# A change to a kernel

A Trainium2 kernel in Tile. Each change is traced through the code before it is run; then its result is given, and at the end why.

## The inputs

From the reference program:

~~~python
D_MODEL = 1024
BATCH = 1
SEQ = 256
DEPTH = 1
HEAD_DIM = 64
N_BRANCH = 4
BRANCH_WIDTH = D_MODEL // 2
SWA_HEADS = BRANCH_WIDTH // HEAD_DIM
SWA_KV_HEADS = SWA_HEADS // 4
SWA_WINDOW = 128
SWA_BLOCK = 128
CONV_CH = BRANCH_WIDTH
CONV_WIDTH = 31
FOX_HEADS = BRANCH_WIDTH // HEAD_DIM
FOX_QBLOCK = 128
FOX_FGATE_BIAS = 3.0
MOBA_HEADS = BRANCH_WIDTH // HEAD_DIM
MOBA_BLOCK = 256
MOBA_TOPK = 3
MOBA_QCHUNK = 128
D_FF = 2816
FFN_CONV_WIDTH = 3
REL_BUCKETS = 32
REL_MAX_DIST = 128
N_BIAS_HEADS = SWA_HEADS + MOBA_HEADS
EPS = 1e-6
NEG = -1e30
IN_SIZES = (
    SWA_HEADS * HEAD_DIM, SWA_KV_HEADS * HEAD_DIM, SWA_KV_HEADS * HEAD_DIM,
    2 * CONV_CH,
    FOX_HEADS * HEAD_DIM, FOX_HEADS * HEAD_DIM, FOX_HEADS * HEAD_DIM, FOX_HEADS,
    MOBA_HEADS * HEAD_DIM, MOBA_HEADS * HEAD_DIM, MOBA_HEADS * HEAD_DIM,
    N_BRANCH * D_MODEL,
)
D_IN = sum(IN_SIZES)
IN_SPLITS = tuple(int(s) for s in np.cumsum(IN_SIZES)[:-1])
CHUNK = 64
Q_BLOCK = 128
X_HEADS = 4
def setup_inputs(seed=0):
    out = dict(first_inputs(seed))
    for name, value in second_inputs(seed + 1).items():
        if name != "x":
            out[name + "_2"] = value
    return out
def setup_inputs(seed=0):
    import zlib
    import numpy as np
    out = dict(_drawn_inputs(seed))
    spreads = {}
    factors = {'sinks': 3.907,
     'lambda_k2_2': 3.256,
     'xattn_norm_g_2': 5.12,
     'mem_norm_g_2': 5.295,
     'b_gu_2': 47.185,
     'b_down_2': 54.216,
     'final_norm_g_2': 7.928,
     'ffn_norm_g_2': 6.332,
     'b_router_2': 8.0}
    for name, (base, spread) in spreads.items():
        noise = np.random.default_rng([zlib.crc32(name.encode()), seed]).standard_normal(out[name].shape)
        drawn = base * np.exp(spread * noise) if base else spread * noise
        out[name] = __import__('jax').numpy.asarray(drawn.astype(out[name].dtype))
    for name, factor in factors.items():
        out[name] = (out[name] * factor).astype(out[name].dtype)
    return out
~~~

## The kernel

This version passes the check below. Parts that the changes do not touch are left out, as marked.

~~~python
import math
from contextlib import ExitStack, contextmanager
import numpy as np
import concourse.bass as bass
import concourse.tile as tile
from concourse import mybir
from concourse._compat import with_exitstack
from concourse.masks import make_identity
F32 = mybir.dt.float32
F32R = mybir.dt.float32r
BF16 = mybir.dt.bfloat16
I32 = mybir.dt.int32
U32 = mybir.dt.uint32
AF = mybir.ActivationFunctionType
ALU = mybir.AluOpType
AX = mybir.AxisListType
PSUM = bass.MemoryType.PSUM
NEG = -1e30
P = 128
T = 256
D = 1024
DFF = 2816
NFC = DFF // P
NE = 32
# ... lines 25 to 31 stand in the diff
    large = 16 + (np.log(np.maximum(d, 1) / 16) / math.log(8) * 16).astype(np.int64)
    b = np.where(d < 16, d, np.minimum(large, 31))
    return [int(np.argmax(b == i)) for i in range(32)] + [T]
@with_exitstack
def kernel_body(ctx: ExitStack, tc: tile.TileContext, A, out, probe=None, stop=None):
    nc = tc.nc
    V, S, G, PE = nc.vector, nc.scalar, nc.gpsimd, nc.tensor
    ld = nc.sync.dma_start
    ldc = nc.sync.dma_start
    def stopped(n):
        return stop is not None and stop == n
    def pr(name, ap):
        if probe and name in probe:
            ld(probe[name], ap)
    last = {}
    def mark():
        return dict(last)
    @contextmanager
    def behind(m):
        with ExitStack() as es:
            for ins in m.values():
                es.enter_context(tc.issue_after(ins.ins))
            yield
    const = ctx.enter_context(tc.tile_pool(name="const", reuse_waits="tile", bufs=1))
    rawp = ctx.enter_context(tc.tile_pool(name="raw", reuse_waits="tile", bufs=NRAW))
    rawx = ctx.enter_context(tc.tile_pool(name="raw_x", reuse_waits="tile", bufs=SLOTS.count("x")))
    bs_ = ctx.enter_context(ExitStack())
    splitp = bs_.enter_context(tc.tile_pool(name="split", reuse_waits="tile", bufs=3))
    be = ctx.enter_context(ExitStack())
    pn = be.enter_context(tc.tile_pool(name="pn", reuse_waits="tile", bufs=1))
    b0 = ctx.enter_context(ExitStack())
    small = b0.enter_context(tc.tile_pool(name="small0", reuse_waits="tile", bufs=2))
    pst = {}
    def psum_phase(name, **tags):
        if "es" in pst:
            pst["es"].close()
        pst["es"] = ctx.enter_context(ExitStack())
        pst["pool"] = pst["es"].enter_context(tc.tile_pool(name=f"ps_{name}", reuse_waits="tile", bufs=1, space=PSUM))
        pst["tags"] = tags
    def ps(name, tag="mm"):
        return pst["pool"].tile([P, 512], F32, tag=tag, name=name, bufs=pst["tags"][tag])
    psum_phase("b1", mm=3, sc=2, tr=2, y=1)
# ... lines 74 to 76 left out
    G.memset(nhalf, -0.5)
    cmask = small.tile([P, T], F32, name="cmask", bufs=1)
    G.memset(cmask, 0.0)
    G.affine_select(out=cmask[:, P:], in_=cmask[:, P:], pattern=[[-1, P]], compare_op=ALU.is_ge,
# ... lines 81 to 83 left out
    G.memset(tri, 1.0)
    G.affine_select(out=tri[:, :P], in_=tri[:, :P], pattern=[[1, P]], compare_op=ALU.is_ge,
                    fill=0.0, base=0, channel_multiplier=-1)
    def warm(n, tag):
        pw = ps(f"warm{rawc[0]}", tag)
        rawc[0] += 1
        for _ in range(n):
            PE.matmul(pw[:, :P], nhalf[:, 0:1].to_broadcast([P, P]), nhalf[:, 0:1].to_broadcast([P, P]),
# ... lines 92 to 94 left out
    x_t = const.tile([P, 2, D], F32, name="x_t")
    for b in range(2):
        ld(x_t[:, b, :], A["x"][0, b * P:(b + 1) * P, :])
# ... lines 98 to 131 left out
    def raw_tile(shape, pieces):
        rawc[0] += 1
        t = rawp.tile(shape, F32, tag="raw", name=f"raw{rawc[0]}")
        for dst, src in pieces(t):
            last["R"] = ld(dst, src)
# ... lines 137 to 139 left out
    def split(src, shape, eng=None):
        rawc[0] += 1
        hi = splitp.tile(shape, F32R, tag="wh", name=f"wh{rawc[0]}")
        lo = splitp.tile(shape, F32R, tag="wl", name=f"wl{rawc[0]}")
        S.copy(hi, src)
        last["lo"] = (eng or V).tensor_sub(lo, src, hi.bitcast(F32))
        return hi, lo
    def mm3_f(o, w, act, nk, first=True, last=True):
        (wh, wl), (ah, al) = w, act
        for k in range(nk):
            PE.matmul(o, wh[:, k, :], ah[:, k, :], start=first and k == 0, stop=False)
            PE.matmul(o, wh[:, k, :], al[:, k, :], start=False, stop=False)
            PE.matmul(o, wl[:, k, :], ah[:, k, :], start=False, stop=last and k == nk - 1)
    def mm3_t(o, act, k, w, j, first, last):
# ... lines 154 to 156 left out
        PE.matmul(o, al[:, k, :], wh[:, j, :], start=False, stop=last)
    def hilo(hi, lo, src, scale=None):
        if scale is None:
            S.copy(hi, src)
            r = V.tensor_sub(lo, src, hi.bitcast(F32))
        else:
            S.activation(hi, src, AF.Copy if isinstance(scale, float) else AF.Identity, scale=scale)
            r = V.scalar_tensor_tensor(lo, src, scale, hi.bitcast(F32), op0=ALU.mult, op1=ALU.subtract)
# ... lines 165 to 194 left out
    def rstd_of(ss, n, eps, w=1):
        r = small.tile([P, w], F32, tag="rstd", name=f"rstd{rawc[0]}", bufs=4)
        rawc[0] += 1
        V.tensor_scalar(r, ss, 1.0 / n, eps, op0=ALU.mult, op1=ALU.add)
        G.tensor_tensor(r, r, nhalf[:, :w], op=ALU.pow)
        return r
    def sums(name):
        return small.tile([P, 2, 2], F32, tag="ss", name=f"{name}_ss", bufs=2)
    def sq(ss, junk, src, h, b, eng=None):
        if eng is V:
            V.scalar_tensor_tensor(junk, src, 1.0 / D, src, op0=ALU.mult, op1=ALU.mult, accum_out=ss[:, h, b:b + 1])
        else:
            S.activation(junk, src, AF.Square, scale=1.0 / 32, accum_out=ss[:, h, b:b + 1])
    def half(h):
        return slice(h * 512, (h + 1) * 512)
    def rstd2(ss, eps, r):
        V.scalar_tensor_tensor(r, ss[:, 0, :], eps, ss[:, 1, :], op0=ALU.add, op1=ALU.add)
        G.tensor_tensor(r, r, nhalf[:, :2], op=ALU.pow)
        return r
    def small_r(name):
        return small.tile([P, 2], F32, tag="rs2", name=f"{name}_r", bufs=2)
    def scaled(xs, src, r):
        for h in range(2):
            for b in range(2):
                V.tensor_scalar(xs[:, b, half(h)], src[:, b, half(h)], r[:, b:b + 1], None, op0=ALU.mult)
# ... lines 220 to 228 left out
    def to_f(dst, src, g, name, part=(0, 1, 2, 3), pstag="tr"):
        for c2 in part:
            pt = turn(src, c2, name, pstag)
            for i in range(2):
                c = 2 * c2 + i
                r = hilo(dst[0][:, c, :], dst[1][:, c, :], pt[:, i * T:(i + 1) * T], scale=g[:, c:c + 1])
        return r
    b1 = b0
    p1 = b1.enter_context(tc.tile_pool(name="b1", reuse_waits="tile", bufs=1))
    w_in = A["w_in"][0]
    xs = pn.tile([P, 2, D], F32, tag="xs", name="h1_xs", bufs=1)
    ss = sums("h1")
    for b in range(2):
        for h in range(2):
            sq(ss, xs[:, b, half(h)], x_t[:, b, half(h)], h, b, V if h else S)
    scaled(xs, x_t, rstd2(ss, 1e-6, small_r("h1")))
    hact = f_pair(pn, "h1")
    h1_last = {"V": to_f(hact, xs, vec["ln1"], "h1")}
# ... lines 247 to 249 left out
    def rel_bias():
        frev = p1.tile([16, NJ], F32, tag="xln", name="frev")
        starts = bucket_starts()
        for b in range(32):
            j0, j1 = T - starts[b + 1], T - starts[b]
            G.tensor_copy(frev[:, j0:j1], rbt[:, b:b + 1].to_broadcast([16, j1 - j0]))
        G.memset(frev[:, T:], NEG)
        G.memset(frev[0:8, 0:P], NEG)
        return frev
    def scr_steps():
        with behind({"R": last["R"]}):
            ld(scr1, frev)
        yield
        with behind({"R": last["R"]}):
            ld(scr, scr1.unsqueeze(1).to_broadcast([16, P, NJ]))
        yield
    def toeplitz(name, h0):
        t = pn.tile([P, 8, T], F32, tag="t8", name=name, bufs=2)
        with behind({"R": last["R"]}):
# ... lines 269 to 273 left out
    G.memset(hconv[:, :, 0:30], 0.0)
    def taps(c, on_v):
        def first():
            (V if on_v else G).tensor_scalar(convo[:, c, :], hconv[:, c, 0:T], vec["conv_w"][:, c:c + 1],
                                             vec["conv_b"][:, c:c + 1], op0=ALU.mult, op1=ALU.add)
        yield first
        for k in range(1, 31):
            def tap(k=k):
                w = vec["conv_w"][:, k * 4 + c:k * 4 + c + 1]
                if on_v:
                    V.scalar_tensor_tensor(convo[:, c, :], hconv[:, c, k:k + T], w, convo[:, c, :],
                                           op0=ALU.mult, op1=ALU.add)
                else:
                    if not prod:
                        prod.append(p1.tile([P, T + 272], F32, tag="xln", name="prod"))
                    G.tensor_scalar(prod[0][:, :T], hconv[:, c, k:k + T], w, 0.0, op0=ALU.mult, op1=ALU.add)
                    G.tensor_add(convo[:, c, :], convo[:, c, :], prod[0][:, :T])
# ... lines 291 to 301 left out
    def ub_chunks():
        nonlocal frev, scr_step
        for c in range(0, 4, 1):
# ... lines 305 to 307 left out
            ua = split(t[:, :, 0, :], [P, 8, P], None if c else G)
            pa = ps(f"ub_a{c}")
            mm3_f(pa[:, :T], ua, hact, 8)
            ug = split(t[:, :, 1, :], [P, 8, P], None if c else G)
            if c == 0:
                with behind({"lo": last["lo"]}):
# ... lines 314 to 318 left out
            S.activation(th, pg[:, :T], AF.Tanh, scale=0.5)
            V.scalar_tensor_tensor(hconv[:, c, 30:], th, 1.0, pa[:, :T], op0=ALU.add, op1=ALU.mult)
# ... lines 321 to 334 left out
    for g0, g1 in ((0, 388), (388, 774), (774, 1160)):
        n = g1 - g0
        po = [ps(f"tg{g0}_{b}") for b in range(2)]
        for k0 in range(0, 8, 4):
            def pieces(t):
                r = []
                for d0, w, s0 in tcols:
                    a, b = max(d0, g0), min(d0 + w, g1)
                    if a < b:
                        src = w_in[k0 * P:(k0 + 4) * P, s0 + a - d0:s0 + b - d0]
                        r.append((t[:, :, a - g0:b - g0], src.rearrange("(k p) c -> p k c", p=P)))
# ... lines 346 to 359 left out
        for b in range(2):
            for a, z in ((g0, min(NA, g1)), (max(g0, NA), g1)):
                if a < z:
                    S.copy(vcols(b, a, z - a), po[b][:, a - g0:z - g0])
    def qk_group(name, col0, n, scale_n):
        t = pn.tile([P, n, T], F32, tag="k8", name=name, bufs=2)
        for c, u in enumerate(f_units(w_in, col0, n)):
            po = ps(f"{name}{c}")
            mm3_f(po[:, :T], u, hact, 8)
            S.activation(t[:, c, :], po[:, :T], AF.Copy, scale=0.125 if c < scale_n else 1.0)
            fill(4)
        return t
    def swa_qk():
        t = pn.tile([P, 5, T], F32, tag="k8", name="swaqk", bufs=2)
        tr = [raw_tile([P, 8, 2, P], lambda t_: [
            (t_[:, :, 0, :], kview(w_in, slice(h * P, (h + 1) * P))),
            (t_[:, :, 1, :], kview(w_in, slice((h + 2) * P, (h + 3) * P)))]) for h in range(2)]
        for c in range(4):
# ... lines 378 to 382 left out
            S.activation(t[:, c, :], po[:, :T], AF.Copy, scale=0.125)
            fill(4)
        for u in f_units(w_in, 512, 1):
            po = ps("swak")
            mm3_f(po[:, :T], u, hact, 8)
            S.copy(t[:, 4, :], po[:, :T])
            fill(4)
        return t
    def attention(name, qk, kchunk, vcol, bias, sink=None, extra=None, cq=None):
        yh = p1.tile([P, 4, T], F32R, tag="yh", name=f"{name}_yh", bufs=3)
        yl = p1.tile([P, 4, T], F32R, tag="yl", name=f"{name}_yl", bufs=3)
        for p in range(4):
# ... lines 395 to 397 left out
            for b in (1, 0):
                n = (b + 1) * P
                sc = [ps(f"{name}s{p}{b}{j}", "sc") for j in range(2)]
                for j in range(2):
                    PE.matmul(sc[j][:, :n], qk[j * 64:(j + 1) * 64, p, b * P:(b + 1) * P],
                              qk[j * 64:(j + 1) * 64, kchunk(p), 0:n], start=True, stop=extra is None)
                for j in range(2):
                    if extra is not None:
# ... lines 406 to 408 left out
                    V.tensor_tensor_reduce(out=nl[:, :n], in0=sc[j][:, :n], in1=bias(p, j)[:, T - n:],
                                           scale=-1.0, scalar=sink[0](p, j) if sink else 3.0e38,
                                           op0=ALU.add, op1=ALU.min, accum_out=nm[:, i:i + 1])
                    eb = nm[:, i:i + 1]
                    if cq is not None:
# ... lines 414 to 418 left out
                    S.activation(pm[:, :n], nl[:, :n], AF.Exp, bias=eb, scale=-1.0,
                                 accum_out=den[:, i:i + 1])
                    pt_[j, b] = pm
            if sink is not None:
# ... lines 423 to 429 left out
            for j in range(2):
# ... lines 431 to 439 left out
                S.copy(pts, ptr[:, :384])
# ... lines 441 to 460 left out
    v5 = load_vecs("v5", [("attn", r128(A["attn_norm_g_2"]), 8), ("xattn", r128(A["xattn_norm_g_2"]), 8),
# ... lines 462 to 464 left out
                     ("last", A["final_norm_g_2"].rearrange("(c p) -> c p", p=P), 8)])
# ... lines 466 to 473 left out
    V.tensor_scalar(ab, ab, 1.0, None, op0=ALU.add)
    S.activation(lg, ab, AF.Ln)
    V.tensor_scalar(y0, y0, 0.0, None, op0=ALU.min)
# ... lines 477 to 486 left out
    G.memset(nlr, 0.0)
    G.memset(pick, 0.0)
    for q in range(3):
        rows_ = slice(32 * q, 32 * q + 8)
        G.tensor_copy(pick[rows_, :], ident[rows_, rows_])
        for b in range(2):
            G.tensor_copy(nlr[:, b, rows_], nlf[:, b * 8:(b + 1) * 8])
# ... lines 494 to 504 left out
    def fox_extra(sc, p, j, b):
        h = 2 * p + j
        n = (b + 1) * P
        PE.matmul(sc[:, :n], pick[:72, h:h + 1].to_broadcast([72, P]), crow[:72, :n], start=False, stop=True)
# ... lines 509 to 515 left out
    merged = pn.tile([P, 8, T], F32, tag="xs", name="merged", bufs=1)
    def gate_proj(n, y, first):
        gu = f_units(w_in, 4872 + n * D, 8)
        wb = A["w_br"][0, n]
        for d2 in range(4):
            cols = slice(d2 * T, (d2 + 1) * T)
            for i in range(2):
# ... lines 523 to 527 left out
                S.activation(tg, pg[:, :T], AF.Tanh, scale=0.5, bias=vec["b_gate"][:, n * 8 + d:n * 8 + d + 1])
# ... lines 529 to 540 left out
                if first:
                    V.scalar_tensor_tensor(merged[:, d, :], tg, 1.0, pp[:, :T], op0=ALU.add, op1=ALU.mult)
                else:
                    V.scalar_tensor_tensor(tg, tg, 1.0, pp[:, :T], op0=ALU.add, op1=ALU.mult)
                    G.tensor_add(merged[:, d, :], merged[:, d, :], tg)
# ... lines 546 to 559 left out
    for b in range(2):
# ... lines 561 to 565 left out
        V.bn_stats(out=bs, in_=pt)
        V.bn_aggr(out=mv, in_=bs)
        r = rstd_of(mv[:, 1:2], 1.0, 1e-6)
        V.tensor_scalar(xln[:, b, :], pt, mv[:, 0:1], r, op0=ALU.subtract, op1=ALU.mult)
    yb = (p1.tile([P, 4, T], F32R, tag="yh", name="yb_h", bufs=3),
          p1.tile([P, 4, T], F32R, tag="yl", name="yb_l", bufs=3))
    for c in range(4):
# ... lines 573 to 576 left out
        S.activation(hb, pt[:, :T], AF.Identity, scale=vec["cln_g"][:, c:c + 1], bias=vec["cln_b"][:, c:c + 1])
        th = small.tile([P, T], F32, tag="th", name=f"clth{c}")
        S.activation(th, hb, AF.Tanh)
        V.scalar_tensor_tensor(hb, th, 1.0, hb, op0=ALU.add, op1=ALU.mult)
# ... lines 581 to 583 left out
    mem_t = p1.tile([P, 2, D], F32, tag="memt", name="mem_t")
    for b in range(2):
        ld(mem_t[:, b, :], A["mem_2"][0, b * P:(b + 1) * P, :])
    mj = p1.tile([P, D], F32, tag="convo", name="mj")
    ss = sums("hm")
    for b in range(2):
        for h in range(2):
            sq(ss, mj[:, half(h)], mem_t[:, b, half(h)], h, b, V if h else S)
# ... lines 592 to 595 left out
    mv_ = pn.tile([P, 2, D], F32, tag="k8", name="mv_", bufs=2)
    wkv = A["w_ckv_2"][0]
    def mem_k_units():
        for c, u in enumerate(f_units(wkv, 0, 8)):
            po = ps(f"mk{c}")
            mm3_f(po[:, :T], u, hm, 8)
            S.copy(mk[:, c, :], po[:, :T])
            yield
    def mem_v(h):
        return dense_steps(hm, wkv, D + h * 512, 512, 8,
                           lambda b, po: S.copy(mv_[:, b, h * 512:(h + 1) * 512], po))
# ... lines 607 to 609 left out
    def go(g, n=99):
        for _ in range(n):
            if next(g, g) is g:
# ... lines 613 to 618 left out
    for c in range(8):
        hilo(mg[0][:, c, :], mg[1][:, c, :], merged[:, c, :], scale=0.5)
    def add_x(h, ss, junk=None):
        def f(b, po):
            V.tensor_add(x_t[:, b, half(h)], po, x_t[:, b, half(h)])
            sq(ss, ps(f"jk{rawc[0]}", "y") if junk is None else junk[:, b, half(h)], x_t[:, b, half(h)], h, b)
        return f
    xs = pn.tile([P, 2, D], F32, tag="xs", name="h2_xs", bufs=1)
    ss = sums("h2")
    for h in range(2):
        dense_t(mg, A["w_out"][0], h * 512, 512, 8, add_x(h, ss, xs))
    scaled(xs, x_t, rstd2(ss, 1e-6, small_r("h2")))
    pr("xm", x_t)
# ... lines 632 to 638 left out
    small = b2.enter_context(tc.tile_pool(name="small2", reuse_waits="tile", bufs=2))
    h2 = f_pair(pn, "h2")
    to_f(h2, xs, vec["ln2"], "h2", pstag="da")
    go(mem_v(0))
    gb = p2.tile([P, D], F32, name="fg")
    ldc(gb, A["final_g"].unsqueeze(0).broadcast_to([P, D]))
    gb_2 = p2.tile([P, D], F32, name="fg2")
# ... lines 646 to 652 left out
    def rotary_and_lambda():
# ... lines 654 to 665 left out
        for nm, quarter in (("sin", 0.0), ("cos", 0.25)):
            kk = p2.tile([P, 2, 8], F32, name=f"rk_{nm}")
            rr = const.tile([P, 2, 8], F32, name=f"rr_{nm}")
            V.tensor_scalar(kk, ang, 1.0 / (2 * math.pi), quarter, op0=ALU.mult, op1=ALU.add)
            V.tensor_scalar(kk, kk, MAGIC, None, op0=ALU.add)
            V.tensor_scalar(kk, kk, MAGIC, None, op0=ALU.subtract)
            V.scalar_tensor_tensor(rr, kk, -C1, ang, op0=ALU.mult, op1=ALU.add)
            V.scalar_tensor_tensor(rr, kk, -C2, rr, op0=ALU.mult, op1=ALU.add)
            V.scalar_tensor_tensor(rr, kk, -C3, rr, op0=ALU.mult, op1=ALU.add)
            V.tensor_scalar(rr, rr, quarter * 2 * math.pi, 3.1415925, op0=ALU.add, op1=ALU.min)
            V.tensor_scalar(rr, rr, -3.1415925, None, op0=ALU.max)
            S.activation(rr, rr, AF.Sin)
            sc_.append(rr)
# ... lines 679 to 684 left out
        V.tensor_scalar(ls[:, 2:3], ls[:, 2:3], LAM_INIT, None, op0=ALU.subtract)
# ... lines 686 to 688 left out
    iota_s = const.tile([P, CAP], F32, name="iota_s")
# ... lines 690 to 692 left out
    def expert_constants():
        ld(wr, A["w_router_2"][0].rearrange("(k p) e -> p k e", p=P))
        ld(brt, A["b_router_2"].broadcast_to([P, NE]))
        G.iota(iota_e, pattern=[[1, NE]], base=0, channel_multiplier=0, allow_small_or_imprecise_dtypes=True)
        G.iota(iota_s, pattern=[[1, CAP]], base=1, channel_multiplier=0, allow_small_or_imprecise_dtypes=True)
# ... lines 698 to 702 left out
        bg_raw = p2.tile([NE, 2 * D], F32, name="bg_raw")
# ... lines 704 to 711 left out
    def ff_conv(u, cc, name):
# ... lines 713 to 715 left out
        last["S"] = S.activation(o, po[:, :T], AF.Identity, scale=vec["fw2"][:, cc:cc + 1],
                                 bias=vec["fb"][:, cc:cc + 1])
        for tap, sh in (("fw1", 1), ("fw0", 2)):
            last["V"] = V.scalar_tensor_tensor(o[:, sh:], po[:, :T - sh], vec[tap][:, cc:cc + 1], o[:, sh:],
                                               op0=ALU.mult, op1=ALU.add)
        return o
    def ff_down(c, act, wd):
        for h in range(2):
            for b in range(2):
                mm3_t(dacc[h][b], (act[0][:, :, b * P:(b + 1) * P], act[1][:, :, b * P:(b + 1) * P]), 0,
                      (wd[0][:, :, h * 512:(h + 1) * 512], wd[1][:, :, h * 512:(h + 1) * 512]), 0,
                      c == 0, c == NFC - 1)
    prev = None
    for c in range(NFC):
# ... lines 730 to 739 left out
        if c == 16:
            with behind(mark()):
                G.tensor_mul(gb_2, gb, gb)
# ... lines 743 to 746 left out
        V.scalar_tensor_tensor(g, th, 1.0, g, op0=ALU.add, op1=ALU.mult)
        last["G"] = G.tensor_mul(g, g, v)
        act = tuple(p2.tile([P, 1, T], F32R, tag=f"fa{q}", name=f"fa{q}{c}", bufs=3) for q in "hl")
        hilo(act[0][:, 0, :], act[1][:, 0, :], g)
        if c % 2 == 0:
            rd_ = raw_tile([P, 2, D], lambda t: [
# ... lines 753 to 755 left out
        prev = (c, act, split(rd_[:, c % 2:c % 2 + 1, :], [P, 1, D]))
# ... lines 757 to 759 left out
    xs = pn.tile([P, 2, D], F32, tag="xs", name="h3_xs", bufs=1)
# ... lines 761 to 763 left out
    for h in range(2):
        for b in range(2):
            V.tensor_add(x_t[:, b, half(h)], dacc[h][b], x_t[:, b, half(h)])
            sq(ss, xs[:, b, half(h)], x_t[:, b, half(h)], h, b)
    psum_phase("b3", mm=3, sc=2, tr=2, y=1)
    h3 = f_pair(pn, "h3")
    lo_end = to_f(h3, x_t, vec["fgattn"], "h3", pstag="sc")
    go(units, 1)
    with behind({"V": lo_end}):
        for h in range(2):
            for b in range(2):
                V.scalar_tensor_tensor(xs[:, b, half(h)], xs[:, b, half(h)], 1.0, gb_2[:, half(h)], op0=ALU.mult,
                                       op1=ALU.mult, accum_out=s2[:, h, b:b + 1])
    r1 = small_r("r1")
    V.scalar_tensor_tensor(r1, ss[:, 0, :], 1e-6, ss[:, 1, :], op0=ALU.add, op1=ALU.add)
    V.scalar_tensor_tensor(s2[:, 2, :], r1, 1e-5, s2[:, 0, :], op0=ALU.mult, op1=ALU.add)
    V.tensor_add(r12, s2[:, 2, :], s2[:, 1, :])
    G.tensor_tensor(r12, r12, nhalf[:, :2], op=ALU.pow)
    G.tensor_tensor(r1, r1, nhalf[:, :2], op=ALU.pow)
    for b in range(2):
        V.scalar_tensor_tensor(x_t[:, b, :], x_t[:, b, :], r1[:, b:b + 1], gb, op0=ALU.mult, op1=ALU.mult)
    pr("x1", x_t)
# ... lines 786 to 790 left out
    small = b3.enter_context(tc.tile_pool(name="small3", reuse_waits="tile", bufs=2))
# ... lines 792 to 797 left out
    G.memset(pa[:, :, 0:HP], 0.0)
    def pool_units():
# ... lines 800 to 805 left out
        S.copy(rall, pr_[:, :T])
# ... lines 807 to 811 left out
    qkt = pn.tile([P, 2, 16, 64], F32, tag="xs", name="qkt")
    qkT = p3.tile([P, 2, 4, T], F32, name="qkT")
    def turn_qk(w):
        for c2 in range(2):
# ... lines 816 to 821 left out
            S.activation(qkT[:, w, c2 * 2:c2 * 2 + 2, :].rearrange("p a t -> p (a t)"), pt, AF.Copy,
                         scale=0.125 if w == 0 else 1.0)
    def ev_qk(w):
        def ev(b, po):
            S.activation(qkt[:, b, w * 8:(w + 1) * 8, :].rearrange("p a d -> p (a d)"), po, AF.Copy,
                         scale=r12[:, b:b + 1])
            x1 = qkt[:, b, w * 8:(w + 1) * 8, 0:8]
            x2 = qkt[:, b, w * 8:(w + 1) * 8, 8:16]
            cb = cost[:, b, :].unsqueeze(1).to_broadcast([P, 8, 8])
            sb = sint[:, b, :].unsqueeze(1).to_broadcast([P, 8, 8])
# ... lines 832 to 846 left out
    vdd = dense_steps(h3, w2, 1536, 512, 8,
                      lambda b, po: S.activation(vd_[:, b, :], po, AF.Copy, scale=r12[:, b:b + 1]))
# ... lines 849 to 852 left out
    G.memset(dmask, 0.0)
    G.memset(dmask[0:64, P + 64:], NEG)
    mix = {}
    def softmax_rows(sc, n, mask, nm, den, name):
        nl = small.tile([P, T], F32, tag="nl", name=f"{name}nl", bufs=3)
        V.tensor_tensor_reduce(out=nl[:, :n], in0=sc, in1=mask, scale=-1.0, scalar=3.0e38,
                               op0=ALU.add, op1=ALU.min, accum_out=nm)
        pm = small.tile([P, T], F32, tag="pm", name=f"{name}pm", bufs=8)
        S.activation(pm[:, :n], nl[:, :n], AF.Exp, bias=nm, scale=-1.0, accum_out=den)
        return pm
    hd = [dict() for _ in range(4)]
    def d_scores(h):
# ... lines 865 to 880 left out
        for b in (1, 0):
# ... lines 882 to 884 left out
            V.scalar_tensor_tensor(p0[:, :n], p1_[:, :n], rd[:, 2 + b:3 + b], p0[:, :n], op0=ALU.mult,
                                   op1=ALU.add)
        hd[h]["p"] = pms
    def d_turn(h):
# ... lines 889 to 894 left out
        S.copy(pts, ptr[:, :384])
# ... lines 896 to 912 left out
    def d_out(h):
# ... lines 914 to 916 left out
        hilo(mix[0][:, 4 + h, :], mix[1][:, 4 + h, :], pt[:, :T], scale=vec["subln"])
    def pool_windows():
        ramp = small.tile([P, HP], F32, name="ramp", bufs=1)
        G.iota(ramp, pattern=[[1, HP]], base=1, channel_multiplier=0, allow_small_or_imprecise_dtypes=True)
        icnt = small.tile([P, 4, HP], F32, name="icnt", bufs=1)
        for g_ in range(4):
            V.tensor_scalar(icnt[:, g_, :], ramp, float(2 << g_), None, op0=ALU.min)
# ... lines 924 to 926 left out
        for g_ in range(4):
            sh = 1 << g_
            lo_ += sh
            V.tensor_add(dst[:, g_:, lo_:], src[:, g_:, lo_:], src[:, g_:, lo_ - sh:L - sh])
            V.scalar_tensor_tensor(pm_[:, g_, :], dst[:, g_, HP:], 1.0 / (2 << g_), pa[:, g_, HP:],
                                   op0=ALU.mult, op1=ALU.subtract)
            V.tensor_mul(icnt[:, g_, :], dst[:, g_, HP:2 * HP], icnt[:, g_, :])
            V.tensor_sub(pm_[:, g_, 0:HP], icnt[:, g_, :], pa[:, g_, HP:2 * HP])
            src, dst, other = dst, other, dst
    def pool_out():
        wp_raw = raw_tile([P, 4, P], lambda t: [(t, A["w_pool_2"][0].rearrange("g c d -> c g d"))])
        wp = split(wp_raw, [P, 4, P])
        for g_ in range(4):
            ah = small.tile([P, 1, T], F32R, tag="pah", name=f"pah{g_}")
            al = small.tile([P, 1, T], F32R, tag="pal", name=f"pal{g_}")
            hilo(ah[:, 0, :], al[:, 0, :], pm_[:, g_, :])
            po = ps(f"pp{g_}")
            mm3_f(po[:, :T], (wp[0][:, g_:g_ + 1, :], wp[1][:, g_:g_ + 1, :]), (ah, al), 1)
            hilo(mix[0][:, g_, :], mix[1][:, g_, :], po[:, :T], scale=vec["pscale"][:, g_:g_ + 1])
# ... lines 946 to 978 left out
    xs = pn.tile([P, 2, D], F32, tag="xs", name="h4_xs", bufs=1)
    ss = sums("h4")
    dense_t(mix, A["w_out_2"][0], 0, 512, 8, add_x(0, ss, xs))
    wo = dense_steps(mix, A["w_out_2"][0], 512, 512, 8, add_x(1, ss, xs))
    go(wo, 3)
    h4 = f_pair(pn, "h4", ("t8", "t8"), 2)
    to_f(h4, x_t, vec["xattn"], "h4", part=(0, 1))
    go(wo)
    r4 = rstd2(ss, 1e-5, const.tile([P, 2], F32, name="r4"))
    pr("x2", x_t)
# ... lines 989 to 993 left out
    small = b4.enter_context(tc.tile_pool(name="small4", reuse_waits="tile", bufs=2))
# ... lines 995 to 997 left out
    def cq_ev(c, po):
        S.activation(cq_[:, c, :], po[:, :T], AF.Copy, scale=1.0 / 16)
# ... lines 1000 to 1006 left out
    for c, u, po in first:
        mm3_f(po[:, :T], part_k(u, 0, 4), part_k(h4, 0, 4), 4, last=False)
    to_f(h4, x_t, vec["xattn"], "h4", part=(2, 3))
# ... lines 1010 to 1012 left out
    def c_scores(h):
# ... lines 1014 to 1016 left out
        for b in range(2):
# ... lines 1018 to 1024 left out
            S.activation(pm, sc[:, :T], AF.Exp, bias=nm[:, 2 + b:3 + b], scale=r4[:, b:b + 1],
# ... lines 1026 to 1028 left out
            pms.append(pm)
        hd[h]["p"] = pms
    def c_turn(h):
# ... lines 1032 to 1036 left out
        S.copy(pts, ptr)
# ... lines 1038 to 1063 left out
    c_values(2)
    c_turn(3)
    go(wo, 2)
    c_values(3)
    go(wo)
    wo = dense_steps(co, A["w_co_2"][0], 512, 512, 8, add_x(1, ss))
    go(wo, 3)
    hT = pn.tile([P, 8, T], F32, tag="xs", name="hT", bufs=1)
    def router_turn(part):
        for c2 in part:
            pt = turn(x_t, c2, "mt", "tr")
            for i in range(2):
                c = 2 * c2 + i
                if i == 0:
                    S.activation(hT[:, c, :], pt[:, i * T:(i + 1) * T], AF.Copy, scale=vec["ffn"][:, c:c + 1])
                else:
                    V.tensor_scalar(hT[:, c, :], pt[:, i * T:(i + 1) * T], vec["ffn"][:, c:c + 1], None,
                                    op0=ALU.mult)
    router_turn((0, 1))
    go(wo)
    router_turn((2, 3))
    pr("x3", x_t)
    lps = ps("lps", "y")
    for k in range(8):
        PE.matmul(lps[(k % 4) * NE:(k % 4 + 1) * NE, :T], wr[:, k, :], hT[:, k, :], start=k < 4, stop=k >= 4,
                  tile_position=(0, (k % 4) * NE))
    lsb = splitp.tile([P, T], F32, tag="wl", name="lsb")
    S.copy(lsb, lps[:, :T])
    lp2 = ps("lp2", "sc")
    for b in range(2):
        PE.matmul(lp2[:, b * NE:(b + 1) * NE], lsb[:, b * P:(b + 1) * P], ident4, start=True, stop=True)
    rm = rstd2(ss, 1e-5, const.tile([P, 2], F32, name="rm"))
    lg = const.tile([P, 2, NE], F32, name="lg_")
    for b in range(2):
        last["V"] = V.scalar_tensor_tensor(lg[:, b, :], lp2[:, b * NE:(b + 1) * NE], rm[:, b:b + 1], brt,
                                           op0=ALU.mult, op1=ALU.add)
    b4.close()
    if stopped("cross"):
        return
    be.close()
    bs_.close()
    psum_phase("moe", mm=3, sc=2, tr=2, y=1)
# ... lines 1106 to 1124 stand in the diff
    st_ = small.tile([P, 2, 8], F32, tag="st_", name="st_", bufs=1)
    for b in range(2):
        V.max(out=t8[:, b, :], in_=lg[:, b, :])
    V.tensor_scalar(st_[:, :, 4:5], t8[:, :, 0:1], -1.0, None, op0=ALU.mult)
    for b in range(2):
        V.max_index(i8[:, b, :], t8[:, b, :], lg[:, b, :])
# ... lines 1131 to 1137 stand in the diff
        V.tensor_tensor(oh[:, b], iota_e.unsqueeze(2).to_broadcast([P, NE, TOPK]),
                        fi[:, b, :].unsqueeze(1).to_broadcast([P, NE, TOPK]), op=ALU.is_equal)
    with nc.allow_low_precision(reason="0 or 1"):
        V.tensor_reduce(out=selb, in_=oh, axis=AX.X, op=ALU.add)
    pos_ps = ps("pos_ps", "y")
    PE.matmul(pos_ps[:, 0:NE], stri[:, :P], selb[:, 0, :], start=True, stop=True)
    PE.matmul(pos_ps[:, NE:2 * NE], stri[:, P:], selb[:, 0, :], start=True, stop=False)
    PE.matmul(pos_ps[:, NE:2 * NE], stri[:, :P], selb[:, 1, :], start=False, stop=True)
    pos1 = mp.tile([P, 2, NE], F32, name="pos1")
    V.scalar_tensor_tensor(pos1.rearrange("p b e -> p (b e)"), pos_ps[:, :2 * NE], 1.0,
                           selb.rearrange("p b e -> p (b e)"), op0=ALU.add, op1=ALU.mult)
    def gates():
        V.reciprocal(st_[:, :, 6:7], st_[:, :, 5:6])
        for b in range(2):
            V.tensor_scalar(st_[:, b, 0:TOPK], st_[:, b, 0:TOPK], st_[:, b, 6:7], None, op0=ALU.mult)
            V.tensor_tensor(oh[:, b], oh[:, b], st_[:, b, 0:TOPK].unsqueeze(1).to_broadcast([P, NE, TOPK]),
                            op=ALU.mult)
        V.tensor_reduce(out=gate, in_=oh, axis=AX.X, op=ALU.add)
        V.tensor_scalar(gateh, gate, 0.5, None, op0=ALU.mult)
    gateh = mp.tile([P, 2, NE], F32, name="gateh")
    cnt_i = mp.tile([P, NE + 1], I32, name="cnt_i")
    def counts():
        cnt_ps = ps("cnt_ps", "y")
        PE.matmul(cnt_ps[:, 0:NE], stri[:, P:], selb[:, 0, :], start=True, stop=False)
        PE.matmul(cnt_ps[:, 0:NE], stri[:, P:], selb[:, 1, :], start=False, stop=True)
        cmax = small.tile([P, 1], F32, tag="cmax", name="cmax", bufs=1)
        V.tensor_copy(cnt_i[:, 0:NE], cnt_ps[:, 0:NE])
        V.reduce_max(out=cmax, in_=cnt_ps[:, 0:NE], axis=AX.X)
        V.tensor_copy(cnt_i[:, NE:NE + 1], cmax)
    def add_b_down():
        bd_raw = small.tile([NE, D], F32, tag="gs", name="bd_raw", bufs=1)
        ldc(bd_raw, A["b_down_2"][0])
        gT = small.tile([NE, T], F32, tag="sgT", name="gT", bufs=1)
        pt = ps("gT_ps", "tr")
        for b in range(2):
            PE.transpose(pt[:NE, b * P:(b + 1) * P], gate[:, b, :], ident)
        V.tensor_copy(gT, pt[:NE, :T])
        for b in range(2):
            for h in range(2):
                po = ps(f"bd{b}{h}", "sc")
                sl = slice(h * 512, (h + 1) * 512)
                PE.matmul(po, gT[:, b * P:(b + 1) * P], bd_raw[:, sl], start=True, stop=True)
# ... lines 1180 to 1194 stand in the diff
        if xg is None:
            xg = small.tile([P, 8, n * CAP], F32, tag="xg", name=f"xg{name}", bufs=1)
# ... lines 1197 to 1206 stand in the diff
    slot = [0]
    def slot_tile():
        rawc[0] += 1
        pool = slots[SLOTS[slot[0] % len(SLOTS)]]
# ... lines 1211 to 1217 stand in the diff
            last["D"] = ld(t, src)
    def gu_piece(src, k, t):
        in_turn(t, src[k * P:(k + 1) * P, :])
        return t
    def dn_piece(src, k, t):
        t = t.rearrange("p (k c) -> p k c", k=2)
        in_turn(t, src[2 * k * P:(2 * k + 2) * P, :].rearrange("(k p) c -> p k c", p=P))
        return t
    def load_gu(src):
        return [gu_piece(src, k, slot_tile()) for k in range(8)].__getitem__
    def load_dn(src, halves=False):
        w = [dn_piece(src, k, slot_tile()) for k in range(4 - halves)]
        if halves:
            t = slot_tile().rearrange("p (k c) -> p k c", k=2)
            for i in range(2):
                ld(t[:, i, :], src[(6 + i) * P:(7 + i) * P, :])
            w.append(t)
        return w.__getitem__
    def gu_product(wt, xg, col, name, chunk=None):
        pgu = [ps(f"gu{name}_{n}") for n in range(2)]
        if chunk:
            chunk(0)
        for k in range(8):
            if chunk and k < 7:
                chunk(k + 1)
            w = wt(k)
            for n in range(2):
                for cg in range(2):
                    PE.matmul(pgu[n][cg * CAP:(cg + 1) * CAP, :], xg[:, k, col:col + CAP],
                              w[:, cg * D + n * 512:cg * D + (n + 1) * 512], start=k == 0, stop=k == 7)
        return pgu
    def gu_out(pgu, name):
        gs = small.tile([P, D], F32, tag="gs", name=f"gs{name}", bufs=1)
        for n in range(2):
            S.copy(gs[:, n * 512:(n + 1) * 512], pgu[n])
        return gs
    def swiglu(gs, bcol, name, into=None):
        pts = []
        for h in range(2):
            pt = ps(f"gt{name}_{h}", "tr")
# ... lines 1258 to 1269 stand in the diff
                            bcol[:, 8 + 4 * h:12 + 4 * h].unsqueeze(2).to_broadcast([P, 4, CAP]), op=ALU.add)
            V.tensor_scalar(g_, g_, 7.0, None, op0=ALU.min)
            V.tensor_scalar(u_, u_, 7.0, -7.0, op0=ALU.min, op1=ALU.max)
# ... lines 1273 to 1281 stand in the diff
                w = wt(k // 2)
# ... lines 1283 to 1289 stand in the diff
        pt = ps(f"sg{name}", "tr")
        for b in range(2):
            PE.transpose(pt[:, b * P:(b + 1) * P], sg[:, b, :], ident)
        sgT = small.tile([P, T], F32, tag="sgT", name=f"sgT{name}", bufs=1)
        S.copy(sgT, pt[:, :T])
        return sgT
    def scatter(y, sg, name):
        sgT = turn_gates(sg, name)
        for b in range(2):
            po = [ps(f"sc{name}{b}{h}", "sc") for h in range(2)]
            for h in range(2):
                PE.matmul(po[h], sgT[h * CAP:(h + 1) * CAP, b * P:(b + 1) * P], y[h * CAP:(h + 1) * CAP, :],
# ... lines 1302 to 1308 stand in the diff
        chunk = None
        if o == 0:
            st["S"] = one_hot(pos1[:, :, e:e + GR], GR, f"g{g}")
            st["xg"], chunk = gather(st["S"], GR, f"g{g}")
        st["S", e] = st["S"][:, :, o, :]
        return gu_product(load_gu(w_gu[e]), st["xg"], o * CAP, f"e{e}", chunk)
    def back(e, hh):
        y = dn_product(load_dn(w_dn2[e]), hh, f"e{e}")
        scatter(y, gated(st["S", e], gateh[:, :, e], f"e{e}"), f"e{e}")
    gu = front(0)
    with behind({"V": last["V"]}):
        gates()
    def overflow():
        most = nc.values_load(cnt_i[0:1, NE:NE + 1], min_val=0, max_val=T)
        with tc.If(most > CAP):
            with tc.For_i(0, NE, 1) as e:
                ne = nc.values_load(cnt_i[0:1, bass.ds(e, 1)], min_val=0, max_val=T)
                with tc.If(ne > CAP):
                    pgc = small.tile([P, 2, 2], F32, tag="pgc", name="pgc", bufs=1)
                    pc, gc = pgc[:, :, 0:1], pgc[:, :, 1:2]
                    bc = small.tile([P, 16], F32, tag="bc", name="bc", bufs=1)
                    V.tensor_copy(pc, pos1[:, :, bass.ds(e, 1)])
                    V.tensor_copy(gc, gateh[:, :, bass.ds(e, 1)])
                    V.tensor_copy(bc, bgu[:, :, bass.ds(e, 1)].rearrange("p c o -> p (c o)"))
# ... lines 1333 to 1339 stand in the diff
                        V.tensor_scalar(pc, pc, float(CAP), None, op0=ALU.subtract)
                        s_ = one_hot(pc, 1, f"o{blk}", os_)
                        _, chunk = gather(s_, 1, f"o{blk}", oxg)
                        wg = w_gu[bass.ds(e, 1)].rearrange("o k c -> (o k) c")
# ... lines 1344 to 1350 stand in the diff
        gu = front(e + 1)
        back(e, hh)
        if e == 12:
            with behind({"V": last["V"]}):
                counts()
                add_b_down()
    e0, e1 = NE - 2, NE - 1
    h0 = swiglu(gu_out(gu, f"e{e0}"), bgu[:, :, e0], f"e{e0}")
    wd0, wg1, wd1 = load_dn(w_dn2[e0]), load_gu(w_gu[e1]), load_dn(w_dn2[e1], halves=True)
    work = slots["t"].tile([P, 2 * D], F32, tag="raw", name="work")
    gb2 = work[:, D:]
    for h in range(2):
        pt = ps(f"gb2_{h}", "tr")
        for c in range(4):
            PE.matmul(pt[:, c * P:(c + 1) * P], vec["last"][:, 4 * h + c:4 * h + c + 1].to_broadcast([P, P]), ident,
                      start=True, stop=True)
        S.copy(gb2[:, half(h)], pt)
    overflow()
    h1 = work[:, :512].rearrange("p (h c s) -> p h c s", h=2, c=4)
    acc = [[None, None], [None, None]]
    def to_psum(b, h):
        acc[b][h] = ps(f"acc{b}{h}", "mm" if b else "sc")
        PE.matmul(acc[b][h], ident, x_t[:, b, half(h)], start=True, stop=False)
    for b, h in ((0, 0), (0, 1), (1, 0)):
        to_psum(b, h)
    def to_acc(y, sgT, b, h, stop):
        PE.matmul(acc[b][h], sgT[h * CAP:(h + 1) * CAP, b * P:(b + 1) * P], y[h * CAP:(h + 1) * CAP, :],
                  start=False, stop=stop)
    sgT = turn_gates(gated(st["S"][:, :, e0 % GR, :], gateh[:, :, e0], f"e{e0}"), f"e{e0}")
    y = dn_product(wd0, h0, f"e{e0}")
    for b, h in ((0, 0), (0, 1), (1, 0)):
        to_acc(y, sgT, b, h, False)
    gs = gu_out(gu_product(wg1, st["xg"], (e1 % GR) * CAP, f"e{e1}"), f"e{e1}")
    h1 = swiglu(gs, bgu[:, :, e1], f"e{e1}", into=[h1[:, h] for h in range(2)])
    to_psum(1, 1)
    to_acc(y, sgT, 1, 1, False)
    sgT = turn_gates(gated(st["S"][:, :, e1 % GR, :], gateh[:, :, e1], f"e{e1}"), f"e{e1}")
    y = dn_product(wd1, h1, f"e{e1}")
    ssl = mp.tile([P, 3, 2], F32, name="ssl")
    junk = small.tile([P, D], F32, tag="gs", name="jk", bufs=1)
    for b in range(2):
        for h in range(2):
            to_acc(y, sgT, b, h, True)
            sq(ssl, junk[:, half(h)], acc[b][h], h, b)
        r = ssl[:, 2, b:b + 1]
        V.scalar_tensor_tensor(r, ssl[:, 0, b:b + 1], 1e-5, ssl[:, 1, b:b + 1], op0=ALU.add, op1=ALU.add)
        G.tensor_tensor(r, r, nhalf[:, :1], op=ALU.pow)
        for h in range(2):
            V.scalar_tensor_tensor(x_t[:, b, half(h)], acc[b][h], r, gb2[:, half(h)], op0=ALU.mult, op1=ALU.mult)
            ld(out[0, b * P:(b + 1) * P, half(h)], x_t[:, b, half(h)])
_INS = ['x', 'ln1_g', 'w_in', 'b_gate', 'b_fgate', 'sinks', 'conv_w', 'conv_b', 'conv_ln_g', 'conv_ln_b', 'w_br',
        'w_out', 'ln2_g', 'w_up', 'ffn_conv_w', 'ffn_conv_b', 'w_down', 'rel_bias', 'final_g', 'positions_2',
        'mem_2', 'attn_norm_g_2', 'w_in_2', 'w_pool_2', 'pool_scale_2', 'lambda_q1_2', 'lambda_k1_2',
        'lambda_q2_2', 'lambda_k2_2', 'subln_g_2', 'w_out_2', 'xattn_norm_g_2', 'mem_norm_g_2', 'w_cq_2',
        'w_ckv_2', 'w_co_2', 'ffn_norm_g_2', 'w_router_2', 'b_router_2', 'w_gu_2', 'b_gu_2', 'w_down_2',
        'b_down_2', 'final_norm_g_2']
def kernel(**inputs):
# ... lines 1408 to 1420 left out
    o = nc.dram_tensor("out_0_dram", (1, T, D), F32, kind="ExternalOutput").ap()
# ... lines 1422 to 1425 left out
~~~

## The check

Each version is built for the chip and then run in the instruction-level simulator with its race detector on. The run must end, and the outputs must be finite and agree with the reference within bounds. A version can fail by a data race, a semaphore race, a deadlock, NaN or inf, wrong values, a read of memory that it has not written, or a refusal by the build. The simulator fills memory that was never written with NaN and refuses most reads of bytes that still belong to an earlier tile. Tile gives a tile its slot at its first write; tiles of one tag take their slots in the order in which the code first writes them, while other ready work may be reordered; a deadlock over slots is found when the kernel is built. The race detector takes semaphore waits and drains, with what follows from them, as order. Queue order serves between TensorE's matmuls and transposes, except in the row-tile case below; on another engine it does not order a compute instruction's write after an earlier compute instruction's read, whatever the distance. It also counts as data races, when nothing orders them, two engines on one PSUM bank and 32-partition quadrant, reads included; two matmuls from different row tiles of one tiling mode into one bank and quadrant; and two Pool instructions in which different Q7 cores both read or both write the same 16 partitions, the cores being counted from each operand's start partition. A wait on an engine's compute instruction covers its earlier compute instructions. Most reads of SBUF or PSUM bytes last written under another tensor's name are refused, padding included.

## Change 1, to the kernel above

~~~diff
--- before.py
+++ after.py
@@ -25,7 +25,7 @@
 TOPK = 4
 CAP = 64
 NRAW = 6
-SLOTS = "xxtttttppplplbbaappzz"
+SLOTS = "xxtttttppplplbbaappzznn"
 LAM_INIT = 0.8 - 0.6 * math.exp(0.0)
 def bucket_starts():
     d = np.arange(T)
@@ -1106,19 +1106,19 @@
     mp = ctx.enter_context(tc.tile_pool(name="moe", reuse_waits="tile", bufs=1))
     small = ctx.enter_context(tc.tile_pool(name="msmall", reuse_waits="tile", bufs=2))
     slots = {c: ctx.enter_context(tc.tile_pool(name=f"raw_{c}", reuse_waits="tile", bufs=SLOTS.count(c)))
-             for c in "zalbt"}
+             for c in "nzalbt"}
     slots["p"], slots["x"] = rawp, rawx
     w_gu, w_dn2 = A["w_gu_2"][0], A["w_down_2"][0]
-    xsh = mp.tile([P, 2, D], F32R, name="xsh")
-    xsl = mp.tile([P, 2, D], F32R, name="xsl")
-    for b in range(2):
-        S.activation(xsh[:, b, :], x_t[:, b, :], AF.Copy, scale=rm[:, b:b + 1])
-        if b:
-            V.scalar_tensor_tensor(xsl[:, b, :], x_t[:, b, :], rm[:, b:b + 1], xsh[:, b, :].bitcast(F32),
-                                   op0=ALU.mult, op1=ALU.subtract)
-        else:
-            G.tensor_scalar(xsl[:, b, :], x_t[:, b, :], rm[:, b:b + 1], 0.0, op0=ALU.mult, op1=ALU.add)
-            G.tensor_tensor(xsl[:, b, :], xsl[:, b, :].bitcast(F32), xsh[:, b, :].bitcast(F32), op=ALU.subtract)
+    xsp = [mp.tile([P, 2, D], BF16, name=f"xs{i}") for i in range(3)]
+    xr = small.tile([P, D], F32, tag="gs", name="xr", bufs=1)
+    for h in range(2):
+        for b in range(2):
+            hi, mid, lo = (t[:, b, half(h)] for t in xsp)
+            S.activation(hi, x_t[:, b, half(h)], AF.Copy, scale=rm[:, b:b + 1])
+            V.scalar_tensor_tensor(xr[:, half(b)], x_t[:, b, half(h)], rm[:, b:b + 1], hi, op0=ALU.mult,
+                                   op1=ALU.subtract)
+            S.copy(mid, xr[:, half(b)])
+            G.tensor_tensor(lo, xr[:, half(b)], mid, op=ALU.subtract)
     t8 = small.tile([P, 2, 8], F32, tag="t8s", name="t8s", bufs=1)
     i8 = small.tile([P, 2, 8], U32, tag="i8s", name="i8s", bufs=1)
     fi = small.tile([P, 2, TOPK], F32, tag="fi", name="fi", bufs=1)
@@ -1131,7 +1131,7 @@
         S.activation(st_[:, b, 0:TOPK], t8[:, b, 0:TOPK], AF.Exp, bias=st_[:, b, 4:5],
                      accum_out=st_[:, b, 5:6])
     V.tensor_copy(fi, i8[:, :, 0:TOPK])
-    oh = small.tile([P, 2, NE, TOPK], F32, tag="SG", name="oh")
+    oh = small.tile([P, 2, NE, TOPK], F32, tag="SG", name="oh", bufs=1)
     selb = mp.tile([P, 2, NE], BF16, name="selb")
     gate = mp.tile([P, 2, NE], F32, name="gate")
     for b in range(2):
@@ -1180,15 +1180,15 @@
                 V.tensor_add(x_t[:, b, sl], po, x_t[:, b, sl])
     def one_hot(pos_cols, n, name, s_=None):
         if s_ is None:
-            s_ = small.tile([P, 2, n, CAP], F32R, tag="S_", name=f"S{name}")
+            s_ = small.tile([P, 2, n, CAP], BF16, tag="S_", name=f"S{name}")
         io = iota_s.unsqueeze(1).to_broadcast([P, n, CAP])
         for b in range(2):
             last["V"] = V.tensor_tensor(s_[:, b], io, pos_cols[:, b, :].unsqueeze(2).to_broadcast([P, n, CAP]),
                                         op=ALU.is_equal)
         return s_
     def gated(s_, gate_col, name):
-        sg = small.tile([P, 2, 2, CAP], F32, tag="SG", name=f"SG{name}")
-        V.tensor_tensor(sg, s_.bitcast(F32).unsqueeze(2).to_broadcast([P, 2, 2, CAP]),
+        sg = small.tile([P, 2, 2, CAP], F32, tag="SG", name=f"SG{name}", bufs=1)
+        V.tensor_tensor(sg, s_.unsqueeze(2).to_broadcast([P, 2, 2, CAP]),
                         gate_col.unsqueeze(2).unsqueeze(3).to_broadcast([P, 2, 2, CAP]), op=ALU.mult)
         return sg.rearrange("p b q s -> p b (q s)")
     def gather(s_, n, name, xg=None):
@@ -1197,10 +1197,10 @@
         def chunk(c):
             po = ps(f"xg{name}_{c}", "sc")
             i = 0
-            for part in (xsh, xsl):
+            for part in xsp:
                 for b in range(2):
                     PE.matmul(po[:, :n * CAP], part[:, b, c * P:(c + 1) * P],
-                              s_[:, b].rearrange("p n s -> p (n s)"), start=i == 0, stop=i == 3)
+                              s_[:, b].rearrange("p n s -> p (n s)"), start=i == 0, stop=i == 5)
                     i += 1
             S.activation(xg[:, c, :], po[:, :n * CAP], AF.Copy, scale=vec["ffn"][:, c:c + 1])
         return xg, chunk
@@ -1211,7 +1211,7 @@
         slot[0] += 1
         return pool.tile([P, 2 * D], F32, tag="raw", name=f"raw{rawc[0]}")
     def in_turn(t, src):
-        if "D" in last and slot[0] < 32:
+        if "D" in last and slot[0] < 34:
             with behind({"D": last["D"]}):
                 last["D"] = ld(t, src)
         else:
@@ -1258,12 +1258,14 @@
             for c in range(4):
                 PE.transpose(pt[:, c * P:(c + 1) * P], gs[:, (4 * h + c) * P:(4 * h + c + 1) * P], ident)
             pts.append(pt)
-        hh = []
+        if into is None:
+            u_ = small.tile([P, 512], F32, tag="uy", name=f"u_{name}", bufs=1)
+            into = [u_[:, 256 * h:256 * (h + 1)].rearrange("p (c s) -> p c s", c=4) for h in range(2)]
         for h in range(2):
             pv = pts[h].rearrange("p (c q s) -> p c q s", c=4, q=2)
-            g_ = small.tile([P, 4, CAP], F32, tag="g_", name=f"g_{name}{h}", bufs=1)
-            u_ = into[h] if into else small.tile([P, 4, CAP], F32, tag="u_", name=f"u_{name}{h}", bufs=2)
-            t_ = small.tile([P, 4, CAP], F32, tag="tt_", name=f"tt_{name}{h}", bufs=1)
+            g_, t_ = (gs[:, 512 * h + 256 * i:512 * h + 256 * (i + 1)].rearrange("p (c s) -> p c s", c=4)
+                      for i in range(2))
+            u_ = into[h]
             V.tensor_tensor(g_, pv[:, :, 0, :],
                             bcol[:, 4 * h:4 * h + 4].unsqueeze(2).to_broadcast([P, 4, CAP]), op=ALU.add)
             V.tensor_tensor(u_, pv[:, :, 1, :],
@@ -1273,9 +1275,8 @@
             S.activation(t_, g_, AF.Tanh, scale=0.851)
             V.scalar_tensor_tensor(u_, u_, 1.0, g_, op0=ALU.add, op1=ALU.mult)
             V.scalar_tensor_tensor(u_, t_, 1.0, u_, op0=ALU.add, op1=ALU.mult)
-            hh.append(u_)
-        return hh
-    def dn_product(wt, hh, name):
+        return into
+    def dn_product(wt, hh, name, y=None):
         po = ps(f"dn{name}", "y")
         for k in range(8):
             if k % 2 == 0:
@@ -1283,7 +1284,8 @@
             for cg in range(2):
                 PE.matmul(po[cg * CAP:(cg + 1) * CAP, :], hh[k // 4][:, k % 4, :],
                           w[:, k % 2, cg * 512:(cg + 1) * 512], start=k == 0, stop=k == 7)
-        y = small.tile([P, 512], F32, tag="y_", name=f"y{name}", bufs=1)
+        if y is None:
+            y = small.tile([P, 512], F32, tag="uy", name=f"y{name}", bufs=1)
         S.copy(y, po)
         return y
     def turn_gates(sg, name):
@@ -1302,7 +1304,7 @@
                           start=True, stop=True)
             for h in range(2):
                 last["V"] = V.tensor_add(x_t[:, b, half(h)], po[h], x_t[:, b, half(h)])
-    GR = 4
+    GR = 2
     st = {}
     def front(e):
         g, o = divmod(e, GR)
@@ -1333,7 +1335,7 @@
                     wsl = [rawp.tile([P, 2 * D], F32, tag="raw", name=f"wsl{i}") for i in range(2)]
                     oxg = work[:, :D // 2].rearrange("p (c s) -> p c s", c=8)
                     ou = work[:, D // 2:D].rearrange("p (h c s) -> p h c s", h=2, c=4)
-                    os_ = small.tile([P, 2, 1, CAP], F32R, tag="S_", name="os_")
+                    os_ = small.tile([P, 2, 1, CAP], BF16, tag="S_", name="os_")
                     def piece(f, src):
                         return lambda k: f(src, k, wsl[k % 2])
                     for blk in range(1, T // CAP):
@@ -1344,7 +1346,7 @@
                         wd = w_dn2[bass.ds(e, 1)].rearrange("o k c -> (o k) c")
                         g0 = gu_out(gu_product(piece(gu_piece, wg), oxg, 0, f"o{blk}", chunk), f"o{blk}")
                         hh = swiglu(g0, bc, f"o{blk}", into=[ou[:, h] for h in range(2)])
-                        y = dn_product(piece(dn_piece, wd), hh, f"o{blk}")
+                        y = dn_product(piece(dn_piece, wd), hh, f"o{blk}", work[:, :512])
                         scatter(y, gated(s_[:, :, 0, :], gc[:, :, 0], f"o{blk}"), f"o{blk}")
     for e in range(NE - 2):
         hh = swiglu(gu_out(gu, f"e{e}"), bgu[:, :, e], f"e{e}")
~~~

### Trace

**Step 1. The diff, hunk by hunk.**
- `SLOTS` grows from 21 to 23 letters: pool `n`, two slots of [P, 2*D] F32 (8 KiB each per partition).
- `xsh`/`xsl` (F32R) become three BF16 tiles `xsp`, with `xr` as scratch in tag `gs`.
- `oh` and `SG` get `bufs=1`.
- `S_` tiles and `os_` become BF16, and `gated` drops its bitcast.
- `gather` loops over three parts, `stop=i == 5`.
- The `in_turn` limit goes from 32 to 34.
- `swiglu`: `g_` and `t_` move into `gs`; `u_` moves to tag `uy` or to `into`.
- `dn_product`: `y` goes to tag `uy` or to a passed AP.
- `GR` goes from 4 to 2.
- Overflow passes `work[:, :512]` as `y`.

**Step 2. Space.** Growth is 2 x 8 KiB = 16 KiB. Savings are as follows: `xs*` 16 to 12 KiB (4); `S_` 2 x 2 KiB to 2 x 512 B (3); `SG` one slot of 1 KiB (1); `xg` 8 to 4 KiB (4); `g_` 1, `u_` 2, `tt_` 1 and `y_` 2 KiB become one `uy` of 2 KiB (4). The sum is 16 KiB, so the net is zero and the new pool is paid for.

**Step 3. The three-way split.** Is each operand legal and written first? `hi` is written by ScalarE. `xr[:, half(b)]` is written by VectorE from `x_t`, `rm` and `hi`. `mid` is copied from `xr`, and `lo` is written on GpSimd from `xr` and `mid`, all in SBUF. Each (h, b) pair fills its own 512 columns, so all of `xsp` is covered. At h=1 `xr[:, half(b)]` is rewritten after the h=0 readers, an overlap inside one tile that Tile's access tracking orders. Three BF16 parts carry about 24 bits, and the one-hot is exactly 0 or 1 in BF16, so the gathered row keeps close to fp32 accuracy. Matmul operands are both BF16. The group has 3 x 2 = 6 matmuls, i = 0..5, and `stop=i == 5` is the last.

**Step 4. `gs` reused for `g_` and `t_`.** Could VectorE overwrite columns not yet transposed? Both h loops of `PE.transpose` are written before the second loop. `g_` for h=0 takes columns 0..255 and `t_` 256..511; h=1 takes 512..767 and 768..1023. The transposes read these columns earlier, and Tile orders the later write after those reads. No overlap between halves exists.

**Step 5. Tag `uy`, one slot.** In the loop, `u_` of e is written, then `front(e+1)` runs, then `dn_product` reads `u_` before `S.copy(y, po)`, then `scatter` reads `y`, then the next `u_` is written. At the tail, `h0` is live across `overflow()`. There both `into=` and `y=work[:, :512]` are passed, so no `uy` tile is requested inside. After it, `y` of e0 follows `h0`, and the second `y` follows `to_acc(y, sgT, 1, 1, False)`. That order closes.

**Step 6. Overflow's `work[:, :512]`.** It is the same range as `oxg`. `gu_product` has read `oxg` before `dn_product` writes `y`, and the next `gather` writes `oxg` after `scatter` read `y`. `ou` is 512..1023 and `gb2` starts at 1024. These are disjoint or ordered.

**Step 7. `GR = 2`, `S_` and `xg`.** Group g covers e = 2g, 2g+1. `front(2g+2)` writes a new `S_` while `back(2g+1)` still needs group g: two live, two slots. Group g+2 arrives after `back(2g+1)`. At the tail e0=30 and e1=31 are indices 0 and 1 of group 15, and `os_` takes the slot left by group 14, last read in `back(29)`. `xg` of g is last read in `front(2g+1)`, before the next gather. `SG`: `oh` is last used in `gates()`, before the first `gated`. All close.

**Step 8. The slot ring with 23 letters.** Indices: x 0-1, t 2-6, p 7-9, l 10, p 11, l 12, b 13-14, a 15-16, p 17-18, z 19-20, n 21-22. Slot uses per trip: `front(0)` takes 0..7; e=0 takes 8..15 for `front(1)` and 16..19 for `back(0)`; a middle trip takes 12; there are 30 trips, the last ending at 8 + 360 = 368. So the tail starts at 368, and 368 = 16 x 23, index 0.
- `wd0`, 4 tiles: indices 0-3, x x t t.
- `wg1`, 8 tiles: indices 4-11, t t t p p p l p.
- `wd1`, 3 + 1 tiles: indices 12-15, l b b a.

Next comes `work = slots["t"].tile([P, 2 * D], F32, tag="raw", name="work")`. Is a `t` slot free? Pool `t` has `SLOTS.count("t")` = 5 slots, and the five newest tiles there are `wd0[2]`, `wd0[3]`, `wg1[0..2]`. All five are held.

**Step 9. The 21-letter ring for comparison.** 368 mod 21 = 11. `wd0` takes p l b b, `wg1` takes a a p p z z x x, and `wd1` takes 2-5, t t t t. That left the fifth `t` slot, index 6, holding an older tile already consumed, so `work` had room. The change of ring length moves the tail's phase and removes that spare.

**Step 10. Can one of the five be released before `work` is first written?** The first write of `work` is `S.copy(gb2[:, half(h)], pt)`, before `overflow()`. The readers of the held tiles are `y = dn_product(wd0, h0, f"e{e0}")` and `gu_product(wg1, ...)`, both written after `overflow()`. Could the scheduler move the `wd0` product ahead? Its `po` has PSUM tag `y`, one buffer, and the overflow's `dn_product` first writes a tile of that tag earlier in the code; tiles of one tag keep code order. The overflow itself writes `oxg` and `ou` in `work`, so it needs `work`'s slot. Hence `work` waits on `wd0[2]`'s release, which waits on a product that waits on the overflow, which waits on `work`. The cycle is static, independent of whether any expert overflows.

**Step 11. Remaining place: `wsl`.** Pool `p` has 6 slots; the tail holds indices 7, 8, 9, 11, leaving 17 and 18 for the two `wsl` tiles. That closes.

**Step 12. Weighing.** The splits, aliases and space hold. The one fault is the full `t` pool at `work`, certain on every schedule and met while the kernel is built. Forecast: a slot deadlock.

Verdict before the run: it deadlocks (chance of passing: 4 in 100).

### Result

The version deadlocked.

~~~text
DeadlockException: Deadlock detected!
Tile work_13455 (needed by I-13461, InstTensorCopy from kernel.py::1369) is waiting for a slot of tag 'raw' of pool 'raw_t' (bufs=5); all of that tag's slots are held by raw717_13426, raw718_13428, raw719_13430, raw720_13432, raw721_13434.
If the tiles on a line above must be live at the same time, raise bufs= for their tag or give some of them another tag.
  line 1424, in kernel: with _tile.TileContext(nc) as tc:
~~~

## Trying a fix

Steps 8 to 10 found it: raw717 to raw721 are `wd0[2]`, `wd0[3]` and `wg1[0..2]`, filling `raw_t` (bufs=5) when I-13461 needs `work_13455`. The repair must supply a slot that the tail leaves alone; both `z` slots, indices 19 and 20, qualify.

~~~diff
--- before.py
+++ after.py
@@ -1360,5 +1360,5 @@
     h0 = swiglu(gu_out(gu, f"e{e0}"), bgu[:, :, e0], f"e{e0}")
     wd0, wg1, wd1 = load_dn(w_dn2[e0]), load_gu(w_gu[e1]), load_dn(w_dn2[e1], halves=True)
-    work = slots["t"].tile([P, 2 * D], F32, tag="raw", name="work")
+    work = slots["z"].tile([P, 2 * D], F32, tag="raw", name="work")
     gb2 = work[:, D:]
     for h in range(2):
~~~

The tail takes indices 0 to 15, so no tail weight sits in `z`. Its tiles were last read in `back(29)`, which precedes `work` and does not depend on it. The tile size and tag match, so the space total stays the same. `wsl` still has its two `p` slots. The remaining risk is numerical or a race in the split or the aliases, unseen because the build stopped; the trace found neither. Chance of passing: 87 in 100.

The patched version passed the check.

The pass confirms that `work` finds a slot in pool `z`, and that no second fault in the splits, aliases or space trips the check; the patched version was not run on a chip. It cures the fault by moving one tile to slots the tail leaves unused. The change keeps all its parts, and no slot is added. No line reserves a `z` slot for `work` either: one is free because the tail ends at index 15, so the patch too rests on the phase of the ring.

## Why change 1 failed

The message gives the deciding rule: a tile waits for a slot of its own tag and pool, whatever stands free in other pools. With 21 letters the tail began at index 11 and took four `t` tiles, so the fifth slot was left for `work`. No line reserved it; the phase of the ring alone protected the request.

On a chip. The build stops while the instructions are being ordered, so no program exists and nothing reaches a chip.

The trace in hindsight. Steps 8 to 10 decided it: the tail's start at index 0, the five held `t` slots, and the cycle through `work`. Step 9's recount of the 21-letter ring holds as well. Steps 2 and 11 agree with the run of the patched version, which keeps the same space and the same two `p` slots for `wsl`. Step 10's argument that the `wd0` product cannot move ahead of the overflow rests on code order within the PSUM tag `y`; the message confirms the full pool but does not print that argument. Step 10 argues this only for the `wd0` tiles; a cycle needs it for the three `wg1` tiles as well, and there the same code order holds over the PSUM tag `mm`, of which the overflow's `gu_product` writes its tiles first.

To carry over. When a string of slot letters that a kernel cycles through changes, or the number of tiles drawn from it does, recompute the index at which the tail starts and count, per pool, the tiles whose last read is still to come when an extra tile of that pool is first written. A full pool alone only makes the extra tile wait; it is a deadlock where no held slot can be released until that tile has its own.
